# A change to a kernel

A Trainium2 kernel in Tile. Each change is traced through the code before it is run; then its result is given, and at the end why.

## The inputs

From the reference program:

~~~python
D_MODEL = 1024
BATCH = 1
SEQ = 128
DEPTH = 1
DEC_BATCH = 1
DEC_SEQ = 512
PAST_LEN = 128
GRID_W = 64
N_HEADS = 8
N_KV_HEADS = 2
HEAD_DIM = 128
KV_REP = N_HEADS // N_KV_HEADS
ATTN_W = N_HEADS * HEAD_DIM
KV_W = N_KV_HEADS * HEAD_DIM
ROPE_THETA = 10000.0
Q_BLOCK = 128
CONV_W = D_MODEL
CONV_K = 3
D_INNER = 2 * D_MODEL
SSD_HEADDIM = 64
N_SSD_HEADS = D_INNER // SSD_HEADDIM
N_SSD_GROUPS = 8
SSD_HPG = N_SSD_HEADS // N_SSD_GROUPS
D_STATE = 128
SSD_CONV_DIM = D_INNER + 2 * N_SSD_GROUPS * D_STATE
CHUNK = 128
D_FF = -(-8 * D_MODEL // 768) * 256
N_BRANCH = 3
IN_SIZES = (ATTN_W, KV_W, KV_W, CONV_W, CONV_W, CONV_W, D_INNER, SSD_CONV_DIM, 2 * N_SSD_HEADS, N_BRANCH * D_MODEL)
IN_DIM = sum(IN_SIZES)
EPS = 1e-6
kernel_name = 'hybrid_gated_attn_conv_ssd_diffusion_step'
_drawn_inputs = setup_inputs
def setup_inputs(seed: int = 0) -> dict:
    key = jax.random.key(seed)
    ks = iter(jax.random.split(key, 40))
    f32 = jnp.float32
    def nrm(shape, scale):
        return jax.random.normal(next(ks), shape, f32) * scale
    dt0 = jnp.exp(jax.random.uniform(next(ks), (DEPTH, 2, N_SSD_HEADS), f32, np.log(1e-3), np.log(1e-1)))
    return {
        'x_prompt': nrm((BATCH, SEQ, D_MODEL), 1.0),
        'x_sample': nrm((DEC_BATCH, DEC_SEQ, D_MODEL), 1.0),
        'c': nrm((DEC_BATCH, D_MODEL), 1.0),
        'cache_k': nrm((DEC_BATCH, DEPTH, PAST_LEN, N_KV_HEADS, HEAD_DIM), 1.0),
        'cache_v': nrm((DEC_BATCH, DEPTH, PAST_LEN, N_KV_HEADS, HEAD_DIM), 1.0),
        'state_ssd': nrm((DEC_BATCH, DEPTH, 2, N_SSD_HEADS, SSD_HEADDIM, D_STATE), 0.1),
        'c_ctx': nrm((D_MODEL,), 1.0),
        'ada_w': nrm((DEPTH, D_MODEL, 6 * D_MODEL), 0.5 * D_MODEL ** -0.5),
        'ada_b': nrm((DEPTH, 6 * D_MODEL), 0.02),
        'norm1_g': 1.0 + nrm((DEPTH, D_MODEL), 0.02),
        'norm2_g': 1.0 + nrm((DEPTH, D_MODEL), 0.02),
        'w_in': nrm((DEPTH, D_MODEL, IN_DIM), D_MODEL ** -0.5),
        'q_norm_g': 1.0 + nrm((DEPTH, HEAD_DIM), 0.02),
        'k_norm_g': 1.0 + nrm((DEPTH, HEAD_DIM), 0.02),
        'w_attn_o': nrm((DEPTH, ATTN_W, D_MODEL), ATTN_W ** -0.5),
        'conv_w': nrm((DEPTH, CONV_K, CONV_W), CONV_K ** -0.5),
        'w_conv_o': nrm((DEPTH, CONV_W, D_MODEL), CONV_W ** -0.5),
        'ssd_conv_w': nrm((DEPTH, CONV_K, SSD_CONV_DIM), CONV_K ** -0.5),
        'ssd_conv_b': nrm((DEPTH, SSD_CONV_DIM), 0.02),
        'ssd_dt_bias': dt0 + jnp.log(-jnp.expm1(-dt0)),
        'ssd_a_log': jnp.log(jax.random.uniform(next(ks), (DEPTH, 2, N_SSD_HEADS), f32, 1.0, 16.0)),
        'ssd_d': 1.0 + nrm((DEPTH, N_SSD_HEADS), 0.1),
        'ssd_norm_g': 1.0 + nrm((DEPTH, D_INNER), 0.02),
        'w_ssd_o': nrm((DEPTH, D_INNER, D_MODEL), D_INNER ** -0.5),
        'w_merge': nrm((DEPTH, D_MODEL, D_MODEL), D_MODEL ** -0.5),
        'ffn_w1': nrm((DEPTH, D_MODEL, 2 * D_FF), D_MODEL ** -0.5),
        'ffn_w2': nrm((DEPTH, D_FF, D_MODEL), D_FF ** -0.5),
    }
def setup_inputs(seed=0):
    import zlib
    import numpy as np
    out = dict(_drawn_inputs(seed))
    spreads = {}
    factors = {'cache_k': 8.0,
     'cache_v': 8.0,
     'state_ssd': 3.678,
     'norm2_g': 8.0,
     'q_norm_g': 8.0,
     'k_norm_g': 8.123,
     'ssd_d': 8.0,
     'ssd_norm_g': 21.422}
    for name, (base, spread) in spreads.items():
        noise = np.random.default_rng([zlib.crc32(name.encode()), seed]).standard_normal(out[name].shape)
        drawn = base * np.exp(spread * noise) if base else spread * noise
        out[name] = __import__('jax').numpy.asarray(drawn.astype(out[name].dtype))
    for name, factor in factors.items():
        out[name] = (out[name] * factor).astype(out[name].dtype)
    return out
~~~

## The kernel

This version passes the check below. Parts that the changes do not touch are left out, as marked.

~~~python
from contextlib import ExitStack, contextmanager
import numpy as np
import concourse.bass as bass
import concourse.tile as tile
from concourse import mybir
from concourse._compat import with_exitstack
F32 = mybir.dt.float32
F32R = mybir.dt.float32r
AF = mybir.ActivationFunctionType
ALU = mybir.AluOpType
AX = mybir.AxisListType
P = 128
D = 1024
KB = D // P
NLAT = 512
NCTX = 128
T = NLAT + NCTX
NT = T // P
HT = T // 2
# ... lines 20 to 24 left out
HP = 64
NS = 128
GW = HPG * HP
DFF = 2816
EPS = 1e-6
SCALE = HD ** -0.5
# ... lines 31 to 37 stand in the diff
C_SIN = C_COS + 4 * P
C_END = C_SIN + 4 * P
def f32(t):
    return t.bitcast(F32)
class Op:
    def __init__(self, hi, lo):
        self.hi, self.lo = hi, lo
    def __getitem__(self, i):
        return Op(self.hi[i], self.lo[i])
class Weights:
    def __init__(self, tiles):
# ... lines 49 to 54 stand in the diff
        self.tile = pool.tile
@with_exitstack
def layer_kernel(
    ctx: ExitStack,
    tc: tile.TileContext,
    consts, xF, cF, crows, cols, ada1, ada2, rows, w_dt, w_k, w_v, w_q, w_cv, w_x, w_bc, w_z,
    w_gt, w_ao, w_co, w_so, w_mg, w_f1, w_f2, cacheKT, cacheV, state,
    outF, new_k, new_v, new_s,
):
    nc = tc.nc
    pe, act, dve, pool = nc.tensor, nc.scalar, nc.vector, nc.gpsimd
    mult, add, sub = ALU.mult, ALU.add, ALU.subtract
    uid = [0]
    def nm(s):
        uid[0] += 1
        return f"{s}_{uid[0]}"
    const = ctx.enter_context(tc.tile_pool(name="const", bufs=1))
    hpool = ctx.enter_context(tc.tile_pool(name="hpool", bufs=2 * KB))
    wp = ctx.enter_context(tc.tile_pool(name="wp", bufs=2))
    fs = ctx.enter_context(tc.tile_pool(name="fs", bufs=8))
    dr = ctx.enter_context(tc.tile_pool(name="dr", bufs=1, space=bass.MemoryType.DRAM))
    def slot(p=None, tag="s", dt=F32, bufs=None):
        kw = {} if bufs is None else {"bufs": bufs}
        return (p or fs).tile([P, T], dt, tag=tag, name=nm(tag), **kw)
# ... lines 79 to 86 left out
    pv_ = {}
    for k, n in (("ab", 48), ("n1", 8), ("n2", 8), ("xcw", 96), ("xcb", 32), ("cw", 24), ("sg", 16)):
        pv_[k] = par[:, o:o + n]
        o += n
    rws = const.tile([P, rows.shape[0]], F32, name="rws")
    gq, gk = rws[:, 0:128], rws[:, 128:256]
# ... lines 93 to 97 left out
    A1 = const.tile([P, KB, 2], F32, name="A1")
    A2 = const.tile([P, KB, 2], F32, name="A2")
    ssq = const.tile([P, NT, NG], F32, name="ssq")
    D_o = dr.tile([NHEAD, P, T], F32, name="D_o")
    D_c = dr.tile([KB, P, T], F32, name="D_c")
# ... lines 103 to 108 stand in the diff
    def mx():
        return psums[-1].tile([P, 512], F32, tag="mx", name=nm("mx"), bufs=8 - 2 * psums[-1].n_acc)
    @contextmanager
    def psum(n_acc):
        with tc.tile_pool(name=nm("psum"), bufs=2, space=bass.MemoryType.PSUM) as p:
            psums.append(PsumPool(p, n_acc))
            yield
            psums.pop()
    def split(hi_t, lo_t, src, scale=None):
        if scale is None:
            act.copy(hi_t, src)
            dve.tensor_tensor(lo_t, src, f32(hi_t), op=sub)
        else:
            act.mul(hi_t, src, scale)
            dve.scalar_tensor_tensor(lo_t, src, scale, f32(hi_t), op0=mult, op1=sub)
        return Op(hi_t, lo_t)
    def wtiles(shape):
        out = []
        for tag in ("wh", "wl"):
# ... lines 128 to 130 left out
            out.append(t[:, :n].rearrange(f"p ({names}) -> p {names}", **dict(zip("abc", shape))))
        return Op(*out)
    def wraw(src, a, b, n=256):
        t = wp.tile([P, 4, 256], F32, tag="wr", name=nm("wr"), bufs=3)
        nc.sync.dma_start(t[:, :b - a, :n], src[:, a:b])
        return t[:, :b - a, :n]
    def wload(src, k=KB, n=256, urgent=True):
        out = []
        for a in range(0, k, 4):
            b = min(a + 4, k)
            raw, w = wraw(src, a, b, n), wtiles((b - a, n))
            with ExitStack() as pr:
                if urgent:
                    pr.enter_context(tc.high_priority())
                split(w.hi, w.lo, raw)
            out.append(w)
        return Weights(out)
    def qraw(src, a):
        t = wp.tile([P, 2, 4, P], F32, tag="wr", name=nm("wr"), bufs=3)
        nc.sync.dma_start(t, src[:, a])
        return t
    def qload(src):
        out = []
        for a in range(2):
            raw, w = qraw(src, a), wtiles((2, 4, P))
# ... lines 156 to 162 stand in the diff
        w = [wtiles((2, 4, P)) for _ in range(4)]
        with tc.high_priority():
            pool.tensor_tensor(s31[:, 1], r0[:, 1], r1[:, 1], op=add)
            pool.tensor_tensor(s31[:, 0], r0[:, 0], r0[:, 1], op=add)
            pool.tensor_tensor(s24[:, 0], s31[:, 1], r0[:, 0], op=add)
            pool.tensor_tensor(s24[:, 1], s24[:, 0], r1[:, 0], op=add)
            split(w[0].hi[:, 0], w[0].lo[:, 0], r0[:, 0])
            split(w[0].hi[:, 1], w[0].lo[:, 1], s24[:, 0])
            split(w[1].hi, w[1].lo, s31)
            split(w[2].hi, w[2].lo, r1)
            split(w[3].hi[:, 0], w[3].lo[:, 0], s24[:, 1])
        return w
    def sunit(src, forms, uv):
        w = sload(src)
        a, b, c, d = (mx()[:, :HT] for _ in range(4))
        u, v = uv[:, 0], uv[:, 1]
        def product(out, q, form, more=False):
            for i in range(KB // 2):
                l, x = w[q // 2][:, q % 2, i], forms[form][i]
                for j, (y, z) in enumerate(((l.hi, x.hi), (l.hi, x.lo), (l.lo, x.hi))):
                    pe.matmul(out, y, z, start=not more and i == 0 and j == 0, stop=i == KB // 2 - 1 and j == 2,
                              skip_group_check=True)
        def first(f, *args, **kw):
            with tc.high_priority():
                f(*args, **kw)
        def quarters(g):
            product(a, 0, "B11")
            first(act.copy, u, a)
            product(b, 1, "T2")
            first(dve.tensor_tensor, u, u, b, op=sub)
            product(c, 2, "T3")
            first(dve.tensor_tensor, v, c, u, op=sub)
            product(d, 3, "T1")
            first(dve.tensor_tensor, g[:, 3], v, d, op=sub)
            product(a, 4, "B21", True)
            product(c, 5, "T4", True)
            first(dve.tensor_tensor, g[:, 2], c, u, op=sub)
            product(d, 6, "B22", True)
# ... lines 201 to 206 stand in the diff
        pe.matmul(out, l.lo, r.hi, start=False, stop=stop)
    def bank(ps, e):
        return ps[e][:, :HT] if isinstance(ps, tuple) else ps[:, e, :HT]
    def fblock(ps, w, m, b, k, halves=(0, 1), first=True, last=True, start=0):
        for i in range(start, k):
            l = w[:, i, m * P:(m + 1) * P]
            for j, (x, y) in enumerate(((l.hi, b[i].hi), (l.hi, b[i].lo), (l.lo, b[i].hi))):
                for e in halves:
                    pe.matmul(bank(ps, e), x, y[:, e * HT:(e + 1) * HT], start=first and i == 0 and j == 0,
                              stop=last and i == k - 1 and j == 2)
    def fparts(ps, w, m):
        fblock(ps, w, m, h, KB // 2, last=False)
        yield
        fblock(ps, w, m, h, KB, first=False, start=KB // 2)
    def flat(ps):
        return ps.rearrange("p a b -> p (a b)")[:, :T]
    def hv(ps):
        return ps[:, :, :HT]
    def v2(t):
        return t.rearrange("p (a b) -> p a b", a=2)
    def tblock(out, b, blk, w, n=256):
        for i in range(KB):
            mm3(out, b[i][:, blk * P:(blk + 1) * P], w[:, i, :n], i == 0, i == KB - 1)
    def rms_scale(dst, src, n, tmp_pool):
        t = tmp_pool.tile(list(src.shape), F32, tag="rms", name=nm("rms"))
        dve.tensor_scalar(t, src, 1.0 / n, EPS, op0=mult, op1=add)
        pool.tensor_tensor(dst, t, half[:src.shape[0], :src.shape[1]], op=ALU.pow)
    def rowcast(rs, parts, tmp):
        pr = acc()
        lo, hi = parts[0][0], parts[-1][0] + parts[-1][1]
# ... lines 237 to 253 left out
    with tc.tile_pool(name="start", bufs=10) as sp, psum(2):
# ... lines 255 to 267 left out
        act.activation(th, cf, AF.Tanh, scale=0.5)
# ... lines 269 to 281 left out
        def modulation_split(k):
# ... lines 283 to 285 left out
            for i in range(0, KB, 4):
                split(ah[:, i:i + 4], al[:, i:i + 4], aw[:, i:i + 4])
            aws[k] = Op(ah, al)
        def modulation(k):
            pm, w = mx(), aws.pop(k)
            n = 4 if k in ADA_SPLIT else 2
            for i in range(KB):
                if k in ADA_SPLIT:
                    pe.matmul(pm[:n, :256], cr4[:, i, :], w.hi[:, i, :], start=i == 0, stop=False)
                    pe.matmul(pm[:n, :256], cr4[:, i, :], w.lo[:, i, :], start=False, stop=i == KB - 1)
# ... lines 296 to 298 left out
            act.copy(rows1[k][:n, :], pm[:n, :256])
        def modulated(k):
            pt = mx()
# ... lines 302 to 304 left out
            dve.tensor_tensor(mod1[:, k], pt[:, :4].rearrange("p (e s) -> p e s", s=2),
                              pv_["ab"][:, k:16:8].unsqueeze(2).to_broadcast([P, 2, 2]), op=add)
            dve.tensor_scalar(A1[:, k], mod1[:, k, 1], 1.0, pv_["n1"][:, k:k + 1], op0=add, op1=mult)
            hk = slot(sp, "sq", bufs=3)
            for s, (a, n) in enumerate(SEGS):
# ... lines 310 to 315 stand in the diff
            if k + 1 < KB and k + 1 not in aws:
                modulation_load(k + 1)
            if k + 1 in ADA_SPLIT:
                modulation_split(k + 1)
            if k == 1:
# ... lines 321 to 329 left out
    nlc = const.tile([P, NT, W64], F32, name="nlc")
    eas = const.tile([P, NT, W64], F32, name="eas")
    dte = const.tile([P, NT, W64], F32, name="dte")
    cd = const.tile([P, NT, W64], F32, name="cd")
    cw2 = const.tile([P, 128], F32, name="cw2")
    dve.tensor_scalar(cw2[:, :96], pv_["xcw"], 0.5, None, op0=mult)
    dve.tensor_scalar(cw2[:, 96:], pv_["xcb"], 0.5, None, op0=mult)
    def decays():
        N = NT * W64
        c3 = lambda x: x.rearrange("p (c n) -> p c n", n=W64)
        w = wload(w_dt, n=W64)
        ps = acc()
        for i in range(KB):
            l = w[:, i, :W64]
            for j, (x, y) in enumerate(((l.hi, h[i].hi), (l.hi, h[i].lo), (l.lo, h[i].hi))):
# ... lines 345 to 375 left out
        yield
        pa = mx()
        dirs = lambda x, d: x.rearrange("p (c g d r) -> p c g d r", d=2, g=NG, c=NT)[:, :, :, d, :]
        for d, tri in ((0, tri_f), (1, tri_b)):
            for c in range(NT):
                pe.matmul(dirs(pa[:, :N], d)[:, c], tri, dirs(v, d)[:, c], start=True, stop=True)
        dve.tensor_copy(acs, pa[:, :N])
        pt = mx()
        pe.matmul(pt[:, :N], ones, v, start=True, stop=True)
        dve.tensor_copy(tot, pt[:, :N])
        yield
# ... lines 387 to 389 left out
        dve.tensor_tensor(tot, tot, acs, op=sub)
# ... lines 391 to 394 left out
        dve.tensor_tensor(flat2(nlc), q, acs, op=sub)
        at = acc()
        for t in range(NT):
            pe.transpose(flat(at)[:W64, t * P:(t + 1) * P], acs[:, t * W64:(t + 1) * W64], ident)
        asb = slot()
# ... lines 400 to 438 stand in the diff
            dve.scalar_tensor_tensor(t[:, a + 1:a + n], x[:, a:a + n - 1], w0, t[:, a + 1:a + n], op0=mult, op1=add)
            dve.scalar_tensor_tensor(t[:, a:a + n - 1], x[:, a + 1:a + n], w2, t[:, a:a + n - 1], op0=mult, op1=add)
# ... lines 441 to 452 stand in the diff
        nc.sync.dma_start(cs, consts[:, C_COS:])
        cos = lambda t: cs[:, t * P:(t + 1) * P]
        sin = lambda t: cs[:, (4 + t) * P:(5 + t) * P]
        NKT = T + P
        kT = [Op(ap.tile([P, NKT], F32R, name=nm("kh"), bufs=1), ap.tile([P, NKT], F32R, name=nm("kl"), bufs=1))
              for _ in range(NKV)]
        vv = Op(ap.tile([P, 6, 256], F32R, name="vh", bufs=1), ap.tile([P, 6, 256], F32R, name="vl", bufs=1))
        def heads_norm_rope(w, g, store=None, out=None, eager=False):
            raw = ap.tile([P, NT, 256], F32, tag="raw", name=nm("raw"))
            out.append(raw)
            s = ap.tile([P, 2 * NT], F32, tag="ss", name=nm("ss"))
            r = ap.tile([P, 2 * NT], F32, tag="rr", name=nm("rr"))
            def norm(ts):
                c = slice(2 * ts[0], 2 * ts[-1] + 2)
                rms_scale(r[:, c], s[:, c], HD, ap)
                for t in ts:
                    for j in range(2):
                        x = raw[:, t, j * P:(j + 1) * P]
                        dve.scalar_tensor_tensor(x, x, r[:, 2 * t + j:2 * t + j + 1], g, op0=mult, op1=mult)
                if store is not None and ts[-1] == NT - 1:
                    nc.sync.dma_start(store, raw[:, NT - 1, :])
                for t in ts:
                    if t < 4:
                        rope(t)
            def rope(t):
                x = raw[:, t, :].rearrange("p (h d) -> p h d", h=2)
                y = ap.tile([P, 2, P], F32, tag="tmp", name=nm("rot"), bufs=3)
                xv = x.rearrange("p h (i two) -> p h i two", two=2)
                yv = y.rearrange("p h (i two) -> p h i two", two=2)
                sv = sin(t).rearrange("p (i two) -> p i two", two=2)
                for e in range(2):
                    dve.tensor_tensor(yv[:, :, :, e], xv[:, :, :, 1 - e],
                                      sv[:, :, e].unsqueeze(1).to_broadcast([P, 2, 64]), op=mult)
                dve.tensor_tensor(x, x, cos(t).unsqueeze(1).to_broadcast([P, 2, P]), op=mult)
                dve.tensor_tensor(x, x, y, op=add)
            for t in range(NT):
                pq = mx()
                tblock(pq[:, :256], h, t, w)
                sq = ap.tile([P, 256], F32, tag="tmp", name=nm("sq"), bufs=3)
                act.copy(raw[:, t, :], pq[:, :256])
                for j in range(2):
                    act.activation(sq[:, j * P:(j + 1) * P], raw[:, t, j * P:(j + 1) * P], AF.Square,
                                   accum_out=s[:, 2 * t + j:2 * t + j + 1])
                if eager:
                    norm([t])
                yield
            if not eager:
                norm(range(NT))
        def heads_T(raw, j, pieces):
            pt = acc()
            for t in range(NT):
                pe.transpose(flat(pt)[:, t * P:(t + 1) * P], raw[:, t, j * P:(j + 1) * P], ident)
            for dst, a, n in pieces:
                split(dst.hi, dst.lo, flat(pt)[:, a:a + n])
        kraw = []
        run(heads_norm_rope(wload(w_k), gk, new_k, kraw, True))
        wv = wload(w_v, urgent=False)
        for t in range(NT):
            pq = mx()
            tblock(pq[:, :256], h, t, wv)
            split(vv.hi[:, t, :], vv.lo[:, t, :], pq[:, :256])
            if t == NT - 1:
                vo = ap.tile([P, 256], F32, tag="tmp", name="vo", bufs=3)
                dve.tensor_copy(vo, pq[:, :256])
                nc.sync.dma_start(new_v, vo)
        cv = ap.tile([P, 256], F32, tag="tmp", name="cv", bufs=3)
        nc.sync.dma_start(cv, cacheV)
        split(vv.hi[:, 5, :], vv.lo[:, 5, :], cv)
        def scores(head, qT, qb):
# ... lines 522 to 528 stand in the diff
                for l, r, first, last in ((q.hi, kT[g].hi, True, False), (q.hi, kT[g].lo, False, False),
                                          (q.lo, kT[g].hi, False, True)):
                    for e in range(2):
                        pe.matmul(ps[:, e, :HT], l, r[:, P + e * HT:P + (e + 1) * HT], start=first, stop=last)
                sc, po, ax = hv(ps), v2(pr), AX.XY
            else:
                nk = P
                mm3(ps[:, 0, :P], q, kT[g][:, :P], True, True)
                sc, po, ax = ps[:, 0, :P], pr[:, :P], AX.X
            dve.tensor_reduce(m[:, 0:1], sc, op=ALU.max, axis=ax, negate=True)
            dve.tensor_scalar(m[:, 1:2], m[:, 0:1], SCALE, None, op0=mult)
            act.activation(po, sc, AF.Exp, bias=m[:, 1:2], scale=SCALE, accum_out=m[:, 2:3])
            dve.reciprocal(m[:, 3:4], m[:, 2:3])
            act.mul(pr[:, :nk], pr[:, :nk], m[:, 3:4])
            return pr[:, :nk]
        def probs_T(pr):
            pt = acc()
            for i in range(pr.shape[1] // P):
                pe.transpose(flat(pt)[:, i * P:(i + 1) * P], pr[:, i * P:(i + 1) * P], ident)
            return flat(pt)[:, :pr.shape[1]]
        class Head:
            def __init__(self, head, qT):
                self.head, self.qT, self.g = head, qT, head // (NHEAD // NKV)
            def score(self, qb):
                self.pr = getattr(self, "pr", {})
                self.pr[qb] = scores(self.head, self.qT, qb)
            def turn(self, qb):
                pt = probs_T(self.pr.pop(qb))
                if qb == 4:
                    self.cT = Op(ap.tile([P, P], F32R, tag="cTh", name=nm("cTh"), bufs=1),
                                 ap.tile([P, P], F32R, tag="cTl", name=nm("cTl"), bufs=1))
                    split(self.cT.hi, self.cT.lo, pt)
                    return
                if qb % 2 == 0:
                    self.pT = Op(ap.tile([P, NT, 256], F32R, tag="pTh", name=nm("pTh")),
                                 ap.tile([P, NT, 256], F32R, tag="pTl", name=nm("pTl")))
                i = qb % 2
                split(self.pT.hi[:, :, i * P:(i + 1) * P], self.pT.lo[:, :, i * P:(i + 1) * P],
                      pt.rearrange("p (s q) -> p s q", q=P))
            def values(self, qb):
                v = vv[:, :, self.g * HD:(self.g + 1) * HD]
                if qb == 1:
                    self.po, self.ob = mx(), slot()
                if qb < 4:
                    if qb % 2:
                        for s in range(NT):
                            mm3(self.po[:, (qb - 1) * P:(qb + 1) * P], v[:, s if s < 4 else 5, :], self.pT[:, s, :],
                                s == 0, s == NT - 1)
                        if qb == 3:
                            act.copy(self.ob[:, :NLAT], self.po)
                else:
                    pc = mx()
                    mm3(pc[:, :P], v[:, 4, :], self.cT, True, True)
                    act.copy(self.ob[:, NLAT:], pc[:, :P])
                    nc.sync.dma_start(D_o[self.head], self.ob)
        def q_T(raw, j):
            qT = Op(slot(ap, "qh", F32R, 3), slot(ap, "ql", F32R, 3))
            heads_T(raw, j, ((qT, 0, T),))
            return qT
        def keys_T(j):
            heads_T(kraw[0], j, ((kT[j][:, P:P + NLAT], 0, NLAT), (kT[j][:, :P], NLAT, P)))
            ck = ap.tile([P, P], F32, tag="ck", name=nm("ck"), bufs=1)
            nc.sync.dma_start(ck, cacheKT[j])
            split(kT[j].hi[:, T:], kT[j].lo[:, T:], ck)
        raws = {0: []}
        for n, _ in enumerate(heads_norm_rope(wload(w_q[0]), gq, None, raws[0], True)):
# ... lines 595 to 626 stand in the diff
                    assert i // 2 in done
                    heads.append(Head(i, q_T(raws[i // 2][0], i % 2)))
# ... lines 629 to 641 stand in the diff
            for wsrc, names in ((w_x[g], ("x0", "x1")), (w_bc[g], ("B", "C"))):
                w = wload(wsrc)
                for m, name in enumerate(names):
                    blk = 2 * g + m if name[0] == "x" else (16 + g if name == "B" else 24 + g)
                    ps = acc()
                    fblock(ps, w, m, h, KB)
                    xr, t, th = slot(), slot(gp, name), slot()
                    act.copy(v2(xr), hv(ps))
                    act.activation(v2(t), hv(ps), AF.Identity, bias=cw2[:, 96 + blk:97 + blk],
                                   scale=cw2[:, 3 * blk + 1:3 * blk + 2])
                    shifts(t, xr, cw2[:, 3 * blk:3 * blk + 1], cw2[:, 3 * blk + 2:3 * blk + 3])
                    act.activation(th, t, AF.Tanh)
                    dve.scalar_tensor_tensor(t, th, 1.0, t, op0=add, op1=mult)
                    out[name] = t
                    yield
            w = wload(w_z[g])
            zs = out["z"] = gp.tile([P, NT, GW], F32, tag="zs", name=nm("zs"))
            for t in range(NT):
                pz = mx()
                tblock(pz[:, :GW], h, t, w)
                th = gp.tile([P, GW], F32, tag="zt", name=nm("zt"))
                act.activation(th, pz[:, :GW], AF.Tanh, scale=0.5)
                dve.scalar_tensor_tensor(zs[:, t, :], th, 1.0, pz[:, :GW], op0=add, op1=mult)
                if t % 2:
                    yield
            yield
        def heads(t):
# ... lines 669 to 804 left out
    ph = ctx.enter_context(tc.tile_pool(name="ph", bufs=27))
# ... lines 806 to 810 left out
    def split_slots(raw, pl, scale=None, tag="s"):
        return split(slot(pl, tag, F32R), slot(pl, tag, F32R), raw, scale)
    def load_op(src, pl, tag="s"):
# ... lines 814 to 840 left out
        for _ in range(n):
# ... lines 842 to 849 left out
    def load_set(i):
        src, k0 = sets[i][:2]
# ... lines 852 to 856 left out
        if (br, k) not in gates:
# ... lines 858 to 862 left out
    for n, (i, mt) in enumerate(order):
        _, _, wo, br = sets[i]
# ... lines 865 to 895 left out
    run(mods)
    g1, sh2, sc2, g2 = (mod2[:, 8 * i:8 * i + 8, :] for i in range(4))
    modulation_pool.close()
    ff = ctx.enter_context(tc.tile_pool(name="ff", bufs=2))
    def quads():
        return ff.tile([P, 4, HT], F32, tag="g4", name=nm("g4"), bufs=4)
    x1 = []
    for k in range(KB):
        xr = slot(ph)
        nc.sync.dma_start(xr, xF[:, k, :])
        x1.append(xr)
    BLKS = ([(0, P, 0), (P, P, 1), (2 * P, HT - 2 * P, 2)], [(HT, P, 0), (HT + P, P, 1), (HT + 2 * P, HT - 2 * P, 2)])
    def gated_add(dst, ps, gcol, k, halves):
        for e, a, n, s in PIECES:
            if e in halves:
                dve.scalar_tensor_tensor(dst[:, a:a + n], bank(ps, e)[:, a - e * HT:a - e * HT + n], gcol[:, k, s:s + 1],
                                         dst[:, a:a + n], op0=mult, op1=add)
    def merge_half(e):
        sl = slice(e * HT, (e + 1) * HT)
        sq = slot(ph)
        for mt in range(4):
            w = wload(w_mg[mt])
            for m in range(2):
                k = 2 * mt + m
                ps = acc()
                fblock(ps, w, m, mops, KB, halves=(e,))
                gated_add(x1[k], ps, g1, k, (e,))
                q = slot() if k else sq
                act.activation(q[:, sl], x1[k][:, sl], AF.Square)
# ... lines 925 to 933 stand in the diff
        rr = rstd_row(sq, BLKS[e], pt2, fs)
        names = ("B11", "B21") if e == 0 else ("B12", "B22")
        for n in names:
            hf[n], forms[n] = quads(), [None] * 4
        for i in range(KB // 2):
            for n, k in zip(names, (i, i + 4)):
                t, y = slot(), hf[n][:, i]
                for f, a, c, s in PIECES:
                    if f == e:
                        x = t[:, a:a + c]
                        dve.scalar_tensor_tensor(x, x1[k][:, a:a + c], A2[:, k, s:s + 1], rr[:, a:a + c], op0=mult, op1=mult)
# ... lines 945 to 966 stand in the diff
    def hidden(i, raws):
        aops[i] = [split_slots(t, fs) for t in raws]
    sq0 = list(merge_half(0))[-1]
    second = merge_half(1)
    for n in range(2):
        next(second)
    norm_half(0, sq0)
    sq1 = list(second)[-1]
    wg, wu = qload(w_f1[0, 0]), qload(w_f1[1, 0])
    pss = [acc() for _ in range(4)]
    for n, (w, m) in enumerate(((wg, 0), (wg, 1), (wu, 0), (wu, 1))):
# ... lines 978 to 984 stand in the diff
    for ps in pss[:2]:
        th = slot(ph)
        act.activation(v2(th), hv(ps), AF.Tanh, scale=0.5)
        dve.scalar_tensor_tensor(v2(th), v2(th), 1.0, hv(ps), op0=add, op1=mult)
        ths.append(th)
    for th, ps in zip(ths, pss[2:]):
        dve.scalar_tensor_tensor(v2(th), v2(th), 0.5, hv(ps), op0=mult, op1=mult)
    hidden(0, ths)
    banks.close()
    ctx.enter_context(psum(0))
    def ff_gate(i):
        g, th = quads(), quads()
        uv = v2(slot(ph))
        a = sunit(w_f1[0, i], forms, uv)(g)
        act.activation(th[:, 0], a, AF.Tanh, scale=0.5)
        act.activation(th[:, 1:], g[:, 1:], AF.Tanh, scale=0.5)
# ... lines 1001 to 1003 left out
    def ff_up(i, th):
        g = quads()
        uv = v2(slot(ph))
        a = sunit(w_f1[1, i], forms, uv)(g)
# ... lines 1008 to 1010 left out
        hidden(i, (t[:, :T], t[:, T:]))
# ... lines 1012 to 1014 left out
        for mt in range(4):
# ... lines 1016 to 1054 left out
def _wt(w, n=256):
    k, m = w.shape
    return np.ascontiguousarray(w.reshape(k // P, P, m // n, n).transpose(2, 1, 0, 3))
def _quarters(w):
    t = _wt(w)
    return t.reshape(*t.shape[:2], 2, 4, 2, P).transpose(0, 1, 2, 4, 3, 5)
def _colblk(v):
    return np.ascontiguousarray(v.reshape(-1, P).T)
_INS = ["consts", "xF", "cF", "crows", "cols", "ada1", "ada2", "rows", "w_dt", "w_k", "w_v", "w_q", "w_cv", "w_x",
        "w_bc", "w_z", "w_gt", "w_ao", "w_co", "w_so", "w_mg", "w_f1", "w_f2", "cacheKT", "cacheV", "state"]
_OUTS = [((KB, P, T), "float32"), ((P, 256), "float32"), ((P, 256), "float32"), ((NG, P, 2 * GW), "float32")]
def _layout(i):
# ... lines 1067 to 1071 left out
    o = {"q": 0, "k": 1024, "v": 1280, "cb": 1536, "z": 4608, "xs": 6656, "B": 8704, "C": 9728, "dt": 10752,
         "g": 10816}
    sl = lambda k, n, s=0: w[:, o[k] + s:o[k] + s + n]
    bc = np.concatenate([np.concatenate([sl("B", NS, g * NS), sl("C", NS, g * NS)], axis=1) for g in range(NG)], axis=1)
    xcw = a["ssd_conv_w"][0]
    f1 = a["ffn_w1"][0]
    gdr = lambda v: np.moveaxis(v.reshape(*v.shape[:-1], NG, HPG), -3, -2)
    d = {
        "consts": _consts(),
        "xF": x.T.reshape(KB, P, T).transpose(1, 0, 2),
        "cF": cc.reshape(2, KB, P).transpose(2, 1, 0),
        "crows": cc,
        "cols": np.concatenate([
            _colblk(a["ada_b"][0]), _colblk(a["norm1_g"][0]), _colblk(a["norm2_g"][0]),
            xcw.reshape(3, 32, P).transpose(2, 1, 0).reshape(P, 96), _colblk(a["ssd_conv_b"][0]),
            a["conv_w"][0].reshape(3, KB, P).transpose(2, 1, 0).reshape(P, 24), _colblk(a["ssd_norm_g"][0])], axis=1),
        "ada1": _wt(ada[:, :2 * D].reshape(D, 2, KB, P).transpose(0, 2, 1, 3).reshape(D, 2 * D)),
        "ada2": ada[:, 2 * D:].T.reshape(32, P, D),
        "rows": np.concatenate([a["q_norm_g"][0], a["k_norm_g"][0], gdr(a["ssd_dt_bias"][0]).reshape(-1),
                                gdr(a["ssd_a_log"][0]).reshape(-1), a["ssd_d"][0]]),
        "w_dt": _wt(gdr(sl("dt", 64).reshape(D, 2, 32)).reshape(D, 64), 64)[0],
# ... lines 1093 to 1103 stand in the diff
        "w_mg": _wt(a["w_merge"][0]),
        "w_f1": _quarters(f1).reshape(2, 11, P, 2, 2, 4, P),
        "w_f2": _wt(a["ffn_w2"][0]),
        "cacheKT": a["cache_k"][0, 0].transpose(1, 2, 0),
        "cacheV": a["cache_v"][0, 0].reshape(P, 256),
        "state": a["state_ssd"][0, 0].reshape(2, NG, HPG, HP, NS).transpose(1, 4, 0, 2, 3).reshape(NG, NS, 2, GW),
    }
    return {k: np.ascontiguousarray(d[k]) for k in _INS}
def kernel(**inputs):
    import concourse.bacc as bacc
    from concourse.bass_utils import run_bass_kernel_spmd
    nc = bacc.Bacc("TRN2", target_bir_lowering=False, num_devices=1, dynamic_dma_scratch_size=1024)
    arrays, args = {}, []
    for name, arr in _layout(inputs).items():
        arrays[f"in_{name}_dram"] = arr
        args.append(nc.dram_tensor(f"in_{name}_dram", arr.shape, mybir.dt.from_np(arr.dtype), kind="ExternalInput").ap())
    for i, (shape, dtype) in enumerate(_OUTS):
        args.append(nc.dram_tensor(f"out_{i}_dram", shape, mybir.dt.from_np(np.dtype(dtype)), kind="ExternalOutput").ap())
# ... lines 1122 to 1125 left out
    yt = y.reshape(D, T).T
    y_sample = np.ascontiguousarray(yt[:NLAT])[None]
    y_prompt = np.ascontiguousarray(yt[NLAT:])[None]
    new_k = nk.reshape(1, 1, NCTX, NKV, HD)
    new_v = nv.reshape(1, 1, NCTX, NKV, HD)
    new_s = np.ascontiguousarray(ns.reshape(NG, NS, 2, HPG, HP).transpose(2, 0, 3, 4, 1)).reshape(
        1, 1, 2, NG * HPG, HP, NS)
    return y_prompt, y_sample, new_k, new_v, new_s
~~~

## The check

Each version is built for the chip and then run in the instruction-level simulator with its race detector on. The run must end, and the outputs must be finite and agree with the reference within bounds. A version can fail by a data race, a semaphore race, a deadlock, NaN or inf, wrong values, a read of memory that it has not written, or a refusal by the build. The simulator fills memory that was never written with NaN and refuses most reads of bytes that still belong to an earlier tile. Tile gives a tile its slot at its first write; tiles of one tag take their slots in the order in which the code first writes them, while other ready work may be reordered; a deadlock over slots is found when the kernel is built. The race detector takes semaphore waits and drains, with what follows from them, as order. Queue order serves between TensorE's matmuls and transposes, except in the row-tile case below; on another engine it does not order a compute instruction's write after an earlier compute instruction's read, whatever the distance. It also counts as data races, when nothing orders them, two engines on one PSUM bank and 32-partition quadrant, reads included; two matmuls from different row tiles of one tiling mode into one bank and quadrant; and two Pool instructions in which different Q7 cores both read or both write the same 16 partitions, the cores being counted from each operand's start partition. A wait on an engine's compute instruction covers its earlier compute instructions. Most reads of SBUF or PSUM bytes last written under another tensor's name are refused, padding included.

## Change 1, to the kernel above

~~~diff
--- before.py
+++ after.py
@@ -31,7 +31,6 @@
 SEGS = ((0, NLAT), (NLAT, NCTX))
 PIECES = ((0, 0, HT, 0), (1, HT, NLAT - HT, 0), (1, NLAT, NCTX, 1))
 FF_PARTS = ((0, 1), (2, 3), (4, 5), (6, 7), (8, 9), (10,))
-ATT_FILL = 2
 ADA_SPLIT = (3, 5)
 C_ID, C_U, C_L, C_ONE, C_MF, C_MB = (i * P for i in range(6))
 C_COS = 6 * P
@@ -49,6 +48,9 @@
         self.tiles = tiles
     def __getitem__(self, i):
         return self.tiles[i[1] // 4][i[0], i[1] % 4, i[2]]
+class Quarters(Weights):
+    def __getitem__(self, i):
+        return self.tiles[i[1] // 4][i[0], i[2].start // P, i[1] % 4]
 class PsumPool:
     def __init__(self, pool, n_acc):
         self.pool, self.n_acc = pool, n_acc
@@ -103,6 +105,7 @@
     D_y = dr.tile([16, P, T], F32, name="D_y")
     D_a = dr.tile([64, T], F32, name="D_a")
     D_g = dr.tile([3 * KB, P, T], F32, name="D_g")
+    D_h = dr.tile([KB, P, T], F32, name="D_h")
     psums = []
     def acc():
         return psums[-1].tile([P, 2, 512], F32, tag="acc", name=nm("acc"), bufs=psums[-1].n_acc)
@@ -156,7 +159,7 @@
             with tc.high_priority():
                 split(w.hi, w.lo, raw)
             out.append(w)
-        return out
+        return Quarters(out)
     def sload(src):
         r0, r1 = qraw(src, 0), qraw(src, 1)
         s31, s24 = (wp.tile([P, 2, 4, P], F32, tag="ws", name=nm("ws"), bufs=2) for _ in range(2))
@@ -201,6 +204,22 @@
             first(dve.tensor_tensor, g[:, 1], u, d, op=add)
             return a
         return quarters
+    def half_op(p, tag, bufs=None):
+        t = slot(p, tag, F32R, bufs)
+        return Op(t[:, :HT], t[:, HT:])
+    def sum_forms(forms, quarter, new):
+        for n in ("T1", "T2", "T3", "T4"):
+            forms[n] = [None] * 4
+        for i in range(KB // 2):
+            b11, b12, b21, b22 = (quarter(n, i) for n in ("B11", "B12", "B21", "B22"))
+            t12, t34 = v2(slot()), v2(slot())
+            pool.tensor_tensor(t12[:, 0], b11, b12, op=sub)
+            pool.tensor_tensor(t12[:, 1], t12[:, 0], b22, op=add)
+            pool.tensor_tensor(t34[:, 0], b12, b22, op=sub)
+            pool.tensor_tensor(t34[:, 1], b21, t12[:, 1], op=sub)
+            for n, t in (("T1", t12[:, 0]), ("T2", t12[:, 1]), ("T3", t34[:, 0]), ("T4", t34[:, 1])):
+                forms[n][i] = new()
+                split(forms[n][i].hi, forms[n][i].lo, t)
     def mm3(out, l, r, start, stop):
         pe.matmul(out, l.hi, r.hi, start=start, stop=False)
         pe.matmul(out, l.hi, r.lo, start=False, stop=False)
@@ -310,6 +329,7 @@
                 act.activation(hk[:, a:a + n], xs[k][:, a:a + n], AF.Identity, scale=A1[:, k, s:s + 1],
                                bias=mod1[:, k, 0, s:s + 1])
             split(h[k].hi, h[k].lo, hk)
+            nc.sync.dma_start(D_h[k], hk)
         for k in range(KB):
             if k not in aws:
                 modulation_load(k)
@@ -400,39 +420,12 @@
         act.copy(asb[:W64, :], flat(at)[:W64, :])
         nc.sync.dma_start(D_a, asb[:W64, :])
     def gate_proj(br, mt):
-        w = wload(w_gt[br, mt])
+        w = qload(w_gt[br, mt])
         for m in range(2):
             g, ps = slot(), acc()
             yield from fparts(ps, w, m)
             act.activation(v2(g), hv(ps), AF.Tanh, scale=0.5)
             nc.sync.dma_start(D_g[KB * br + 2 * mt + m], g)
-            yield
-    def conv_proj(i):
-        us, ts = [], []
-        w = wload(w_cv[1, i])
-        for m in range(2):
-            ps, u = acc(), slot()
-            yield from fparts(ps, w, m)
-            act.copy(v2(u), hv(ps))
-            us.append(u)
-            yield
-        w = wload(w_cv[2, i])
-        wc = pv_["cw"]
-        for m in range(2):
-            blk, u = 2 * i + m, us[m]
-            ps, t = acc(), slot()
-            yield from fparts(ps, w, m)
-            dve.tensor_tensor(v2(u), v2(u), hv(ps), op=mult)
-            act.mul(t, u, wc[:, 3 * blk + 1:3 * blk + 2])
-            shifts(t, u, wc[:, 3 * blk:3 * blk + 1], wc[:, 3 * blk + 2:3 * blk + 3])
-            ts.append(t)
-            yield
-        w = wload(w_cv[0, i])
-        for m in range(2):
-            ps = acc()
-            yield from fparts(ps, w, m)
-            dve.tensor_tensor(v2(ts[m]), v2(ts[m]), hv(ps), op=mult)
-            nc.sync.dma_start(D_c[2 * i + m], ts[m])
             yield
     def shifts(t, x, w0, w2):
         for a, n in SEGS:
@@ -441,12 +434,76 @@
     def run(gen):
         for _ in gen:
             pass
+    GATES = [(br, mt) for br in range(3) for mt in range(4)]
+    PLAIN, SPARE = GATES[:2], GATES[10:]
+    with tc.tile_pool(name="pj", bufs=2) as pj, psum(1):
+        def quads():
+            return pj.tile([P, 4, HT], F32, tag="g4", name=nm("g4"), bufs=6)
+        def rows_of(g):
+            return g.rearrange("p q n -> p (q n)")
+        forms = {"B11": [x[:, :HT] for x in h[:4]], "B12": [x[:, HT:] for x in h[:4]],
+                 "B21": [x[:, :HT] for x in h[4:]], "B22": [x[:, HT:] for x in h[4:]]}
+        hf = []
+        for k in range(KB):
+            t = slot(pj, "hf", bufs=KB)
+            nc.sync.dma_start(t, D_h[k])
+            hf.append(t)
+        def halves(n, i):
+            e = int(n[2]) - 1
+            return hf[i + 4 * (n[1] == "2")][:, e * HT:(e + 1) * HT]
+        def gate_store(br, mt, g):
+            for m in range(2):
+                nc.sync.dma_start(D_g[KB * br + 2 * mt + m], rows_of(g)[:, m * T:(m + 1) * T])
+        def plain_gate(br, mt):
+            w, g = qload(w_gt[br, mt]), quads()
+            for m in range(2):
+                ps = mx(), mx()
+                fblock(ps, w, m, h, KB)
+                for e in range(2):
+                    act.activation(g[:, 2 * m + e], bank(ps, e), AF.Tanh, scale=0.5)
+            gate_store(br, mt, g)
+        def sproj(src):
+            g = quads()
+            return sunit(src, forms, v2(slot(pj, "uv")))(g), g
+        def gate_unit(br, mt):
+            a, g = sproj(w_gt[br, mt])
+            act.activation(g[:, 0], a, AF.Tanh, scale=0.5)
+            act.activation(g[:, 1:], g[:, 1:], AF.Tanh, scale=0.5)
+            gate_store(br, mt, g)
+        def conv_units(i):
+            wc = pv_["cw"]
+            a, u = sproj(w_cv[1, i])
+            act.copy(u[:, 0], a)
+            yield
+            a, x = sproj(w_cv[2, i])
+            dve.tensor_tensor(u[:, 0], u[:, 0], a, op=mult)
+            dve.tensor_tensor(u[:, 1:], u[:, 1:], x[:, 1:], op=mult)
+            t = quads()
+            for m in range(2):
+                blk, sl = 2 * i + m, slice(m * T, (m + 1) * T)
+                act.mul(rows_of(t)[:, sl], rows_of(u)[:, sl], wc[:, 3 * blk + 1:3 * blk + 2])
+                shifts(rows_of(t)[:, sl], rows_of(u)[:, sl], wc[:, 3 * blk:3 * blk + 1], wc[:, 3 * blk + 2:3 * blk + 3])
+            yield
+            a, x = sproj(w_cv[0, i])
+            dve.tensor_tensor(t[:, 0], t[:, 0], a, op=mult)
+            dve.tensor_tensor(t[:, 1:], t[:, 1:], x[:, 1:], op=mult)
+            for m in range(2):
+                nc.sync.dma_start(D_c[2 * i + m], rows_of(t)[:, m * T:(m + 1) * T])
+            yield
+        plain_gate(*PLAIN[0])
+        sum_forms(forms, halves, lambda: half_op(pj, "T", 16))
+        plain_gate(*PLAIN[1])
+        todo = [x for x in GATES if x not in PLAIN + SPARE]
+        dec = decays()
+        for i in range(4):
+            for _ in conv_units(i):
+                next(dec, None)
+                if todo:
+                    gate_unit(*todo.pop(0))
+        run(dec)
     def spare_work():
-        for i in range(4):
-            yield from conv_proj(i)
-        for br in range(3):
-            for mt in range(4):
-                yield from gate_proj(br, mt)
+        for x in SPARE:
+            yield from gate_proj(*x)
     spare = spare_work()
     with tc.tile_pool(name="att", bufs=2) as ap, psum(3):
         cs = ap.tile([P, 8 * P], F32, name="cs", bufs=1)
@@ -522,7 +579,7 @@
             g = head // (NHEAD // NKV)
             q = qT[:, qb * P:(qb + 1) * P]
             ps = acc()
-            pr = slot(ap, "pr")
+            pr = slot(ap, "pr", bufs=4)
             m = ap.tile([P, 4], F32, tag="m", name=nm("m"), bufs=4)
             if qb < 4:
                 nk = T
@@ -595,32 +652,22 @@
             if n in (1, 3):
                 keys_T(n // 2)
         def between():
-            dec = decays()
             for i in range(1, 4):
                 raws[i] = []
                 while i > 1 and i not in ready:
-                    yield from more()
-                yield from heads_norm_rope(wload(w_q[i]), gq, None, raws[i])
+                    yield
+                for t, _ in enumerate(heads_norm_rope(wload(w_q[i]), gq, None, raws[i])):
+                    yield
+                    if t < NT - 1:
+                        yield
                 done.add(i)
-                if i == 1:
-                    yield from more()
-                    next(dec)
-                    yield
-                    next(dec)
-                if i == 2:
-                    next(dec)
-                    yield from more()
-                    run(dec)
             while True:
-                yield from more()
-        def more():
-            next(spare, None)
-            yield
+                yield
         ready, done = set(), set()
         fill = between()
         heads = [Head(0, q_T(raws[0][0], 0)), Head(1, q_T(raws[0][0], 1))]
         seq = [(i, qb) for i in range(NHEAD) for qb in range(5)]
-        for n in range(len(seq) + 2):
+        for n in range(len(seq) + 4):
             if n < len(seq):
                 i, qb = seq[n]
                 if qb == 0 and i >= 2:
@@ -629,13 +676,11 @@
                     ready.add(i // 2 + 1)
                 heads[i].score(qb)
             next(fill)
-            if n % ATT_FILL == 0:
-                next(spare, None)
-            if 2 <= n:
+            if 4 <= n:
+                i, qb = seq[n - 4]
+                heads[i].values(qb)
+            if 2 <= n <= len(seq) + 1:
                 i, qb = seq[n - 2]
-                heads[i].values(qb)
-            if 1 <= n <= len(seq):
-                i, qb = seq[n - 1]
                 heads[i].turn(qb)
     with tc.tile_pool(name="ssd", bufs=2) as gp, psum(2):
         def group_proj(g, out):
@@ -925,9 +970,6 @@
                 if k:
                     dve.tensor_tensor(sq[:, sl], sq[:, sl], q[:, sl], op=add)
                 yield sq if k == KB - 1 else None
-    def half_op(p, tag):
-        t = slot(p, tag, F32R)
-        return Op(t[:, :HT], t[:, HT:])
     forms = {}
     hf = {}
     def norm_half(e, sq):
@@ -945,22 +987,9 @@
                         act.activation(y[:, a - e * HT:a - e * HT + c], x, AF.Identity, bias=sh2[:, k, s:s + 1])
                 forms[n][i] = half_op(hpool, "h")
                 split(forms[n][i].hi, forms[n][i].lo, y)
-    def sum_forms():
-        for n in ("T1", "T2", "T3", "T4"):
-            forms[n] = [None] * 4
-        for i in range(KB // 2):
-            b11, b12, b21, b22 = (hf[n][:, i] for n in ("B11", "B12", "B21", "B22"))
-            t12, t34 = v2(slot()), v2(slot())
-            pool.tensor_tensor(t12[:, 0], b11, b12, op=sub)
-            pool.tensor_tensor(t12[:, 1], t12[:, 0], b22, op=add)
-            pool.tensor_tensor(t34[:, 0], b12, b22, op=sub)
-            pool.tensor_tensor(t34[:, 1], b21, t12[:, 1], op=sub)
-            for n, t in (("T1", t12[:, 0]), ("T2", t12[:, 1]), ("T3", t34[:, 0]), ("T4", t34[:, 1])):
-                forms[n][i] = half_op(ph, "s")
-                split(forms[n][i].hi, forms[n][i].lo, t)
     def plain_half(ps, w, m, e):
         for i in range(KB):
-            l, x = w[i // 4][:, m, i % 4], forms[("B11", "B21", "B12", "B22")[2 * e + i // 4]][i % 4]
+            l, x = w[:, i, m * P:(m + 1) * P], forms[("B11", "B21", "B12", "B22")[2 * e + i // 4]][i % 4]
             for j, (y, z) in enumerate(((l.hi, x.hi), (l.hi, x.lo), (l.lo, x.hi))):
                 pe.matmul(ps[:, e, :HT], y, z, start=i == 0 and j == 0, stop=i == KB - 1 and j == 2)
     aops = {}
@@ -978,7 +1007,7 @@
         plain_half(pss[n], w, m, 0)
         if n == 1:
             norm_half(1, sq1)
-    sum_forms()
+    sum_forms(forms, lambda n, i: hf[n][:, i], lambda: half_op(ph, "s"))
     for n, (w, m) in enumerate(((wg, 0), (wg, 1), (wu, 0), (wu, 1))):
         plain_half(pss[n], w, m, 1)
     ths = []
@@ -1093,11 +1122,11 @@
         "w_k": _wt(sl("k", 256))[0],
         "w_v": _wt(sl("v", 256))[0],
         "w_q": _wt(sl("q", 1024)),
-        "w_cv": _wt(sl("cb", 3072)).reshape(3, 4, P, KB, 256),
+        "w_cv": _quarters(sl("cb", 3072)).reshape(3, 4, P, 2, 2, 4, P),
         "w_x": _wt(sl("xs", 2048)),
         "w_bc": _wt(bc),
         "w_z": _wt(sl("z", 2048)),
-        "w_gt": _wt(sl("g", 3072)).reshape(3, 4, P, KB, 256),
+        "w_gt": _quarters(sl("g", 3072)).reshape(3, 4, P, 2, 2, 4, P),
         "w_ao": _wt(a["w_attn_o"][0]),
         "w_co": _wt(a["w_conv_o"][0]),
         "w_so": _wt(a["w_ssd_o"][0]).reshape(4, P, 2, KB, 256).transpose(2, 0, 1, 3, 4),
~~~

### Trace

**Step 1, the diff in order.**
- `ATT_FILL` is removed.
- `Quarters` is added: indexing over `[P,2,4,P]` weight tiles.
- `D_h`: a new DRAM tile, `[8,128,640]`.
- `qload` now returns `Quarters`.
- `half_op` and `sum_forms` move up and take parameters (fs slots, `new()` tiles).
- `modulated`: a DMA of `hk` into `D_h[k]`.
- `gate_proj` uses `qload`; `conv_proj` is deleted.
- New pool `pj` with `psum(1)`: tags g4 (6), hf (8), T (16), uv (2). It runs 10 gates, the conv branch and `decays`.
- `spare_work` shrinks to two gates.
- `scores`: tag "pr" gets 4 buffers.
- `between` loses `decays` and `more`.
- The attention loop is re-lagged: `values` to n-4, `turn` to n-2.
- The later `half_op`/`sum_forms` are removed, and `plain_half` is reindexed.
- `w_cv` and `w_gt` get the `_quarters` layout.

**Step 2, weight layout.** Does `w[:, i, m * P:(m + 1) * P]` reach the right block? `_quarters` gives (mt, P, k half, m half, k in half, 128), and `src[:, a]` is `[P, m half, 4, 128]`. `Quarters` takes `tiles[i // 4][:, m, i % 4]`. For i=5, m=1 this is k half 1, m half 1, block 1, which is right. The reshape to (3,4,P,2,2,4,P) keeps 12 column groups. `plain_half` with `w[:, i, m * P:...]` gives the indices it had before.

**Step 3, `D_h`.** Is `hk` complete when stored? Both SEGS are written before `split(h[k].hi, h[k].lo, hk)`, and the store follows that. The loads `nc.sync.dma_start(t, D_h[k])` read a tile Tile tracks, so the load waits for the store. All 8 rows are written in k order. This closes.

**Step 4, forms.** `halves("B21", i)` gives `hf[i + 4][:, :320]`, matching `"B21": [x[:, :HT] for x in h[4:]]`. T takes 4 × 4 = 16 tiles against 16 buffers. `sum_forms` uses two fs slots per trip of eight, each freed after its splits. The Pool operands are SBUF tiles starting at partition 0, which is legal for that engine.

**Step 5, PSUM in `pj`.** `psum(1)` gives one acc (2 banks) and 6 mx: 8 banks. A `sunit` holds a, b, c, d, and the last use of `a` depends only on earlier traced work, so no slot cycle arises among the printed users. `plain_gate` passes a tuple of two mx tiles, which `bank` handles. Lines 345 to 375 of `decays` are left out, and so is its PSUM use there.

**Step 6, conv units.** Live g4 tiles are u, a gate's g, x and t, at most about five against six. `g[:, 0]` never comes from `quarters`; each caller uses `a` for it: `act.copy(u[:, 0], a)`, the Tanh of `a`, and the products with `a`. `rows_of(t)` halves of 640 match m. The product order (cv1·cv2, shifts, then cv0) is unchanged.

**Step 7, space and spare.** `pj` is 30720 + 20480 + 40960 + 5120 = 97280 bytes per partition. The buffer counts of wh/wl and much of const are left out, so no total can be formed. `todo` holds 8 gates over 12 trips. Consumption of `spare` after attention lies in left-out lines.

**Step 8, "pr" buffers.** At step n, score(n) is written while n-1 and n-2 are unread: three live, four buffers. `self.pr` is a dict keyed by qb, so the longer lag is safe for probabilities.

**Step 9, `pT` under the new lag.** `turn` does `if qb % 2 == 0: self.pT = Op(...)`: one attribute per head, not keyed by qb. Does `values(1)` still see the pair holding blocks 0 and 1? The loop by hand for head 0, where `values` precedes `turn` within a step:
- n=2: turn(0) makes tile X and writes columns 0..127.
- n=3: turn(1) writes X columns 128..255.
- n=4: values(0) only for the guard `if qb == 1`, which is false; qb % 2 is 0, so no matmul. Then turn(2): 2 % 2 == 0, so `self.pT` becomes new tile Y, and Y columns 0..127 are written.
- n=5: values(1) makes `self.po`, and runs `mm3(self.po[:, 0:256], v[...], self.pT[:, s, :], ...)`. `self.pT` is Y here, not X. Only afterwards does turn(3) write Y columns 128..255.

Under the old lag values(1) came at n=3, ahead of turn(2) in that same step, so X was still bound. Nothing in the new text stores X elsewhere; the printed `Head` class is not in the diff.

So the matmul at n=5 reads Y columns 128..255 in all five s blocks before any instruction has written them under that name. Tile orders accesses in traced order, so turn(3)'s write waits behind this read as a WAR; no reordering can rescue it.

**Step 10, what those bytes hold.** Y is the second of the pTh/pTl buffers (ap default `bufs=2`), first used here. Its bytes either were never written, or belonged to earlier tiles of the released `start` or `pj` pools. Either way the read is one of bytes not written as Y. Were the read let through, output columns 0..127 would also use block 2's probabilities in place of block 0's, and X would never be used.

**Step 11, other attention state.** A middle trip: values(3) at n=7 sees Y complete, since turn(3) ran at n=5 and the next head has its own `Head`. values(4) at n=8 reads `cT` written at n=6; head 1 rewrites the single cT buffer at n=11, after that read. Last trip: `range(len(seq) + 4)` runs to n=43 with seq[39], and turn is bounded by `n <= len(seq) + 1`, i.e. seq[39] at n=41. The bounds are right. `between` advances once per step: projections for i=1 take about ten steps, ready for head 2 at n=10, and the `assert i // 2 in done` would trip while tracing if not. Five trips of `heads_norm_rope` yield 5 + 4 = 9 times, so the tenth `next(fill)`, at n=9, exhausts it and sets `done`. That is in time.

**Step 12, weighing.** The projection phase shows no fault in the printed lines; its space total stays unformed. The lag of `values` against the unkeyed `self.pT` fails on every schedule, first at head 0, n=5, as a read of the unwritten right half of Y. The forecast is a refused read of unwritten or foreign bytes, with NaN as the less likely face of the same fault.

Verdict before the run: it reads memory that it has not written, or goes out of bounds (chance of passing: 3 in 100).

### Result

The version read memory that it had not written, or went out of bounds.

~~~text
RuntimeError: Attempt to read data for sbuf tensor pTh_636_4287 (id: 521) accessed memory that's potentially conflicting with
  - T_114_589 (line 80, id: 113)
~~~

## Trying a fix

Steps 9 and 10 found this fault. The refused `pTh_636_4287` fits their tile Y, and `T_114_589` the foreign owner, a "T" tile of the released `pj` pool. A repair must let `values` find its own pair; keying `self.pT` by `qb // 2` keeps the new lag.

~~~diff
--- before.py
+++ after.py
@@ -607,4 +607,5 @@
             def __init__(self, head, qT):
                 self.head, self.qT, self.g = head, qT, head // (NHEAD // NKV)
+                self.pT = {}
             def score(self, qb):
                 self.pr = getattr(self, "pr", {})
@@ -618,8 +619,8 @@
                     return
                 if qb % 2 == 0:
-                    self.pT = Op(ap.tile([P, NT, 256], F32R, tag="pTh", name=nm("pTh")),
-                                 ap.tile([P, NT, 256], F32R, tag="pTl", name=nm("pTl")))
-                i = qb % 2
-                split(self.pT.hi[:, :, i * P:(i + 1) * P], self.pT.lo[:, :, i * P:(i + 1) * P],
+                    self.pT[qb // 2] = Op(ap.tile([P, NT, 256], F32R, tag="pTh", name=nm("pTh")),
+                                          ap.tile([P, NT, 256], F32R, tag="pTl", name=nm("pTl")))
+                i, pT = qb % 2, self.pT[qb // 2]
+                split(pT.hi[:, :, i * P:(i + 1) * P], pT.lo[:, :, i * P:(i + 1) * P],
                       pt.rearrange("p (s q) -> p s q", q=P))
             def values(self, qb):
@@ -630,5 +631,5 @@
                     if qb % 2:
                         for s in range(NT):
-                            mm3(self.po[:, (qb - 1) * P:(qb + 1) * P], v[:, s if s < 4 else 5, :], self.pT[:, s, :],
+                            mm3(self.po[:, (qb - 1) * P:(qb + 1) * P], v[:, s if s < 4 else 5, :], self.pT[qb // 2][:, s, :],
                                 s == 0, s == NT - 1)
                         if qb == 3:
~~~

For head 0, `values(1)` at n=5 now reads X, complete since n=3, and `values(3)` at n=7 reads Y, complete since n=5. Two buffers suffice: head 1's first pair is written at n=7, after X's last read, and its second at n=9, after Y's. No tile or byte is added. What remains is a second fault hidden behind the first, likeliest in left-out consumers of `spare` or in the output values; a pass is likelier. Chance of passing: 83 in 100.

The patched version passed the check.

The pass confirms that reading each pair by `qb // 2` removes the refused read and that the check found no second fault behind it; the patched version was not run on a chip. The patch cures the fault: `values(1)` reads the pair that `turn(0)` and `turn(1)` wrote. The new lag stays, and no buffer is added. The printed `Head` lines show no other place to mend.

## Why change 1 failed

The rule that decides the case stands in the check and in the message: most reads of SBUF or PSUM bytes last written under another tensor's name are refused, this matmul's among them. That head 0 was the first reader is likely; the message names only the tensors.

The same `Head` lines passed before the change because `values` ran at n-2 and `turn` at n-1, so `values(1)` came just ahead of `turn(2)`.

A chip would give wrong values (not run): by the code, the product uses block 2 and stale bytes instead of blocks 0 and 1.

The trace in hindsight. Step 9 decided it, by running the loop for n=2 to 5 with `values` ahead of `turn`; its old-lag comparison (n=3) also recounts correctly.

Recounted and agreeing: 97280 bytes for `pj`, 8 gates over 12 trips, 16 `T` tiles, 9 yields with the tenth `next(fill)` at n=9, and last steps n=41 and n=43.

Step 10 left open whether Y's bytes were never written or came from `start` or `pj`; the message points to a `T` tile of `pj`. Step 7's unformed space total is settled by the simulator having run at all. Step 5 rests partly on left-out lines of `decays`; the patched version's pass shows no fault there.

To carry over. When a software pipeline's lag between producer and consumer calls grows, check each attribute that carries a tile between them: run the loop by hand and see whether the producer rebinds it before the consumer reads it. Here `self.pr` was keyed by `qb` and `self.pT` was not.
